# A change to a kernel

A Trainium2 kernel in raw Bass. Each change is traced through the code before it is run; then its result is given, and at the end why.

## The inputs

From the reference program:

~~~python
D_MODEL = 1024
BATCH = 1
SEQ = 256
DEPTH = 1
NSA_HEADS = 8
NSA_KV_GROUPS = 2
NSA_GROUP = NSA_HEADS // NSA_KV_GROUPS
NSA_HEAD_DIM = 64
ROPE_DIM = NSA_HEAD_DIM // 4
ROPE_THETA = 500000.0
CMP_BLOCK = 32
CMP_STRIDE = 16
CMP_HIDDEN = 256
SLC_BLOCK = 64
SLC_TOPK = 16
WINDOW = 512
Q_BLOCK = 128
RET_HEADS = 4
RET_QK_DIM = 128
RET_V_DIM = 256
RET_CHUNK = 128
RET_ROPE_THETA = 10000.0
D_FF = 2816
CONV_WIDTH = 3
EPS = 1e-6
NEG = -1e30
NSA_Q_W = NSA_HEADS * NSA_HEAD_DIM
NSA_KV_W = NSA_KV_GROUPS * NSA_HEAD_DIM
RET_QK_W = RET_HEADS * RET_QK_DIM
RET_V_W = RET_HEADS * RET_V_DIM
IN_SPLITS = (NSA_Q_W, 6 * NSA_KV_W, 3 * NSA_HEADS, RET_QK_W, RET_QK_W, RET_V_W, RET_V_W, 2 * D_MODEL)
IN_PROJ_W = sum(IN_SPLITS)
DEPTH_2 = 2
N_HEADS_A = 8
D_COMP_A = 32
D_V_A = 2 * D_COMP_A
WIDTH_A = N_HEADS_A * D_V_A
ROPE_DIMS = D_COMP_A // 4
WIDTH_B = 512
CONV_WIDTH_2 = 31
N_GROUPS_C = 4
GROUP_C = 128
WIDTH_C = N_GROUPS_C * GROUP_C
N_BRANCH = 3
def setup_inputs(seed=0):
    out = dict(first_inputs(seed))
    for name, value in second_inputs(seed + 1).items():
        if name != "x":
            out[name + "_2"] = value
    return out
def setup_inputs(seed=0):
    import zlib
    import numpy as np
    out = dict(_drawn_inputs(seed))
    spreads = {}
    factors = {'cmp_pe_k': 8.0,
     'cmp_pe_v': 8.0,
     'ret_gn_w': 6.322,
     'norm_ffn_w': 2.777,
     'ffn_conv_b': 4.691,
     'qnorm_g_2': 5.899,
     'knorm_g_2': 6.627,
     'lambda_q1_2': 8.0,
     'lambda_q2_2': 5.48,
     'subln_g_2': 6.386,
     'conv_b_2': 3.434,
     'conv_ln_g_2': 5.611,
     'conv_ln_b_2': 6.351,
     'b_gate_2': 8.0,
     'norm2_g_2': 3.185}
    for name, (base, spread) in spreads.items():
        noise = np.random.default_rng([zlib.crc32(name.encode()), seed]).standard_normal(out[name].shape)
        drawn = base * np.exp(spread * noise) if base else spread * noise
        out[name] = jnp.asarray(drawn.astype(out[name].dtype))
    for name, factor in factors.items():
        out[name] = (out[name] * factor).astype(out[name].dtype)
    return out
~~~

## The kernel

This version passes the check below. Parts that the changes do not touch are left out, as marked.

~~~python
import math
from contextlib import ExitStack
import numpy as np
import concourse.bass as bass
from concourse import mybir
F32 = mybir.dt.float32
R32 = mybir.dt.float32r
BF16 = mybir.dt.bfloat16
ALU = mybir.AluOpType
ACT = mybir.ActivationFunctionType
AXX = mybir.AxisListType.X
D = 1024
S = 256
# ... lines 14 to 86 left out
SEMAPHORES = (
    "pe_weights", "pe_turned", "pe_small", "act_hi", "act_out", "act_small", "dve_lo", "pool_lo", "dve_out", "dve_small",
    "pool_small", "d_raw0", "d_raw1", "d_raw2", "d_raw3", "d_raw4", "d_raw5", "d_x0", "d_x1", "d_x2", "d_x3", "d_small", "d_small2", "d_gain",
# ... lines 90 to 103 left out
    def wait_ge(self, sem, value):
        if self.passed.get(sem, 0) < value:
            self.passed[sem] = value
            self.op.wait_ge(SEM.get(sem), value)
SEM = {}
class Count:
    def __init__(self, known):
        self.known, self.value, self.now = known, {}, dict.fromkeys(SEMAPHORES, 0)
    def at(self, sem, *names, by=1):
        self.now[sem] += by
        self.name(sem, *names)
        return SEM.get(sem), by
# ... lines 116 to 119 left out
    def on(self, *name):
        return ("d_out", 0) if self.known is None else self.known[name]
# ... lines 122 to 131 left out
        before, self.holds[b], self.of[name] = self.holds[b], name, b
# ... lines 133 to 158 left out
def half(n):
    return slice(n * 512, n * 512 + 512)
def tok(tt):
    return slice(tt * 128, tt * 128 + 128)
# ... lines 163 to 169 left out
        for tt in range(2):
# ... lines 171 to 187 left out
    for tt in range(2):
# ... lines 189 to 207 left out
def place(nc, ctx):
    t = Tiles()
    base = 16640
    def at(name, kb, shape, dt=F32):
        n = int(np.prod(shape[1:])) * (2 if dt == BF16 else 4)
        assert base + int(kb * 1024) + n <= 229344, name
        return nc.alloc_sbuf_tensor_at(name, shape, dt, offset=base + int(kb * 1024))
# ... lines 215 to 231 left out
    n0 = p + 8
# ... lines 233 to 303 left out
    t.W2 = [at(f"W2{i}", y + 4 + i, [128, S]) for i in range(2)]
    t.WT = [at(f"WT{i}", y + 6 + 2 * i, [128, 2, S]) for i in range(2)]
    t.o2 = at("o2", y + 10, [128, 2, 512])
    t.csq = at("csq", y + 14, [128, 4, S])
    t.cv = at("cv", y + 20, [128, 4, S])
    t.mh.append(at("mh2", z, [128, 8, S], R32))
    t.ml.append(at("ml2", z + 8, [128, 8, S], R32))
    t.mg.append(at("mg2", z + 16, [128, 2, 2, 512]))
    t.osq = at("osq", y, [128, D])
    t.psum = ctx.enter_context(nc.psum_tensor("ps", [128, 8, 512], F32))
    t.ps = [t.psum[:, i, :] for i in range(8)]
    t.pb, t.sc, t.tp, t.ob = t.ps[0:4], t.ps[4:6], t.ps[6], t.ps[7]
    return t
def small(t, name):
    a, n = SOFF[name]
    return t.sm[:, a:a + n]
def weights(i, tile):
    kk = PLAN[i][4]
    return tile[:, 0:width(i)].rearrange("p (k n) -> p k n", k=kk)
NORMS = {"n0": ("in", None), "n1": ("mo", None), "n3": ("dn0", 3), "n4": ("out0", None),
         "n5": ("dn1", 5), "n6": ("out1", None)}
LATE = ("n1", "n4", "n6")
def sp_program(sp, t, ev, d):
    at, on = ev.at, ev.on
    offs = [0]
    for i in range(len(PLAN)):
        offs.append(offs[-1] + (0 if i in SUMS else 128 * width(i)))
    def load(sem, dst, src, *names):
        sp.op.dma_start(dst, src).then_inc(*at(sem, *names, by=16))
    def load_raw(i):
        if i >= NRAW:
            sp.wait_ge(*on("used", i - NRAW))
        src = d["in_w"][offs[i]:offs[i + 1]].rearrange("(p n) -> p n", p=128)
        if i < 3:
            for k in range(4):
                load(f"d_{('first', 'second', 'third')[i]}{k}", t.raw[i][:, half(k)], src[:, half(k)], ("raw", i, k))
            return
        load(f"d_raw{i % NRAW}", t.raw[i % NRAW][:, 0:width(i)], src, ("raw", i))
    def row(i):
        return d["in_rows"][i:i + 1, :].to_broadcast([128, D])
    def stack_k(l):
        for tt in range(2):
            sp.wait_ge(*on("free", ("k", l, "T", tt)))
        sp.wait_ge(*on("k rest zero", l))
        for j in range(4):
            for r, src in enumerate((t.kh, t.kh, t.kl)):
                load("d_k", t.kst[32 * r:32 * r + 32, j, :, :].bitcast(F32), src[32 * j:32 * j + 32, :, :].bitcast(F32),
                     *([("k stack", l)] * (j + r == 5)))
    def stack_q(l):
        for tt in range(2):
            sp.wait_ge(*on("free", ("q", l, "T", tt)))
        for j in range(4):
            for r, src in enumerate((t.qh, t.ql, t.qh)):
                load(f"d_q{j}", t.qst[32 * r:32 * r + 32, j:8:4, :, :].rearrange("p g c s -> p g (c s)").bitcast(F32),
                     src[32 * j:32 * j + 32, :, :].rearrange("p (g c) s -> p g (c s)", g=2).bitcast(F32),
                     *([("q stack", l, j)] * (r == 2)))
    def bias(l, j):
        n = GATES[j]
        load(f"d_bias{j % 2}", t.gain[:, half(j % 2)],
             d["in_bias"][l:l + 1, 512 * n:512 * n + 512].to_broadcast([128, 512]), ("gate bias", l, n))
# ... lines 364 to 370 stand in the diff
                load_x(tt, h)
        if i == 12:
            load("d_gain", t.gain[:, :], row(NORMS["n3"][1]), ("gain", "n3"))
        if i == 6:
            load("d_small2", t.sm[:, NEARLY:NSMALL], d["in_small"][:, NEARLY:NSMALL], ("small2",))
        if i == UNITS["up1_0"][0]:
            sp.wait_ge(*on("xn", "n3", 1, 1))
            load("d_gain", t.gain[:, :], row(NORMS["n5"][1]), ("gain", "n5"))
        if i == 8:
            sp.wait_ge(*on("squares", "n0", 1))
            load("d_dec", t.dec[:, :, :], d["in_dec"], ("dec",))
            load("d_ctab", t.ctab[:, :, :], d["in_ctab"], ("ctab",))
        if i == 30:
            sp.wait_ge(*on("pv", 15))
            load("d_gnw", t.gnw[:, :], row(7), ("gnw",))
        if i == 45:
            sp.wait_ge(*on("up starts", 0, "pe"))
            load("d_gf", t.gain_f[:, :], row(2), ("gain", "f3"))
        for l in range(2):
            if i == UNITS[f"xf{l}"][0]:
                sp.wait_ge(*on("q ends", l, "pe"))
                load("d_cs", t.csT[:, :, :], d["in_cs"], ("cs", l))
                load("d_cd", t.cdT[:, :, :], d["in_cd"], ("cd", l))
            if i == UNITS[f"v{l}"][0]:
                sp.wait_ge(*on("xn", ("n3", "n5")[l], 1, 1))
                bias(l, 0)
                bias(l, 1)
            for j in range(2, 6):
                if i == UNITS[f"g{l}_{GATES[j]}"][0]:
                    sp.wait_ge(*on("seeded", f"g{l}_{GATES[j - 2]}", 1))
                    bias(l, j)
            if i == UNITS[f"g{l}_{GATES[0]}"][1]:
                stack_k(l)
            if i == UNITS[f"g{l}_{GATES[1]}"][1]:
                stack_q(l)
        if i not in SUMS:
            load_raw(i)
    for tt, h in ((0, 0), (0, 1), (1, 0)):
        sp.wait_ge(*on("x", "dn2", tt, h))
        load("d_out", d["out"][tok(tt), half(h)], t.x[:, tt, half(h)])
    for piece in range(2):
        sp.wait_ge(*on("x", "dn2", 1, 1, piece))
        col = slice(512 + 256 * piece, 768 + 256 * piece)
        load("d_out", d["out"][tok(1), col], t.x[:, 1, col])
    sp.wait_ge(*ev.mine("d_out"))
def pe_program(pe, t, ev, pb):
    at, on = ev.at, ev.on
    ident = small(t, "ident")
    w2 = [small(t, n).rearrange("p (h d) -> p h d", h=2) for n in ("w2k", "w2v")]
    def take_bank(name):
        b, before = pb.take(name)
        if before:
            pe.wait_ge(*on("free", before))
        return b
    def signalled(ins, names, sem="pe_weights"):
        if names:
            ins.then_inc(*at(sem, *names))
    def mul3(o, sh, sl, mh, ml, start, stop, names=()):
        pe.op.matmul(o, sh, mh, start=start, stop=False, skip_group_check=True)
        pe.op.matmul(o, sh, ml, start=False, stop=False, skip_group_check=True)
# ... lines 431 to 433 left out
    def fixed_bank(name, b):
        before = pb.fix(name, b)
# ... lines 436 to 438 left out
    def turned(name, after, src, n, b=None):
# ... lines 440 to 445 left out
    def rows(u, hi, lo, data=()):
# ... lines 447 to 449 left out
        for what, i, k, kg, tt in rows_steps(u):
            if what == "mul":
# ... lines 452 to 461 left out
                mul3(t.pb[b[tt]][:, 0:n], hi[:, kg, tok(tt)], lo[:, kg, tok(tt)], wh[:, k, :], wl[:, k, :],
# ... lines 463 to 465 left out
    def feats(u, hi, lo, nk, data=None):
# ... lines 467 to 470 left out
        for p in range(pairs):
            for k in range(nk):
# ... lines 473 to 477 left out
                for f in range(2):
                    o = t.pb[b][:, f * S:f * S + S]
                    c = p * 256 + f * 128
                    first, last = k == 0 and f == 0, k == nk - 1
                    pe.op.matmul(o, wh[:, k, c:c + 128], hi[:, k, :], start=first, stop=False, skip_group_check=True)
                    pe.op.matmul(o, wh[:, k, c:c + 128], lo[:, k, :], start=False, stop=False, skip_group_check=True)
                    ins = pe.op.matmul(o, wl[:, k, c:c + 128], hi[:, k, :], start=False, stop=last,
                                       skip_group_check=True)
                if last:
                    ins.then_inc(*at("pe_weights", ("got", u, p), *([("used", i)] if p == pairs - 1 else [])))
                yield
    def short_rows(u, hi, lo):
        i = UNITS[u][0]
        wh, wl = weights(i, t.whi[i % NHI]), weights(i, t.wlo[i % NRAW])
        pe.wait_ge(*on("lo", i))
        for tt in range(2):
            b = take_bank((u, tt))
            for k in range(4):
                mul3(t.pb[b][:, :], hi[:, k, tok(tt)], lo[:, k, tok(tt)], wh[:, k, :], wl[:, k, :], k == 0, k == 3,
                     [("got", u, tt)] * (k == 3) + [("used", i)] * (tt and k == 3))
    def wide_feats(u, b, data, span=8):
        i = UNITS[u][0]
        wh, wl = weights(i, t.whi[i % NHI]), weights(i, t.wlo[i % NRAW])
        pe.wait_ge(*on("hi", i))
        for f in range(2):
            fixed_bank((u, f), b + f)
        for k0 in range(0, 8, span):
            ks = range(k0, k0 + span)
            pairs = [(k, t.ps[b + f], slice(f * 128, f * 128 + 128)) for k in ks for f in range(2)]
            for k in ks:
                for w in data(k):
                    pe.wait_ge(*on(*w))
            for k, o, c in pairs:
                pe.op.matmul(o[:, :], wh[:, k, c], t.hh[:, k, :, :], start=k == 0, stop=False, skip_group_check=True)
            yield
            if k0 == 0:
                pe.wait_ge(*on("lo", i))
            for k, o, c in pairs:
                ins = pe.op.matmul(o[:, 0:S], wl[:, k, c], t.hhi[:, k, :], start=False, stop=k == 7,
                                   skip_group_check=True)
            if ks[-1] == 7:
                ins.then_inc(*at("pe_weights", ("got", u, 0), ("used", i)))
            yield
    def norm_turned(norm, tt, halves=(0, 1)):
        for h in halves:
            turned(("xT", norm, tt, h), [("xn", norm, tt, h)], t.xn[tt][:, half(h)], 4, 4 + 2 * tt + h)
    def first_turned(tt, h):
        turned(("xT", "n0", tt, h), [("x", "in", tt, h)], t.x[:, tt, half(h)], 4, 4 + 2 * tt + h)
    def heads_turned(name, src, nblk, after, banks=None):
        for tt in range(2):
            for g in range(nblk // 4):
                turned((name, tt, g), [after(tt)], src[tt][:, half(g)], 4, banks and banks[tt])
    def x_turned(norm, tt, h):
        for k, n, b in late_groups(tt, h):
            turned(("xT", norm, tt, k), [("x", NORMS[norm][0], tt, h)], t.x[:, tt, k * 128:(k + n) * 128], n, b)
    def late_row(norm):
        for tt in range(2):
            pe.wait_ge(*on("rs wide", norm, tt))
        b = fixed_bank(("rsT", norm), 5)
        for tt in range(2):
            ins = pe.op.transpose(t.ps[b][:, tok(tt)], t.xn[tt][:, 0:128], ident)
        ins.then_inc(*at("pe_turned", ("rsT", norm)))
    def of_norm_feats(norm):
        return lambda k: [("h k", norm, tt, k) for tt in range(2)]
    def warm(n):
# ... lines 543 to 552 stand in the diff
        for kg in ks:
            i, k = UNITS["q"][kg // 4], kg % 4
            pe.wait_ge(*on("h k" if kind == "data" else "h hi", "n0", tt, kg))
            pe.wait_ge(*on("lo" if kind == "weights" else "hi", i, k))
            if kind == "uppers" and kg == 0:
                first[tt] = take_bank(("q", tt))
            a = (t.hlo if kind == "data" else t.hhi)[:, kg, tok(tt)]
            w = weights(i, (t.wlo if kind == "weights" else t.whi)[i])[:, k, :]
            ends = []
            if kg == 7 and kind == ("data" if tt else "weights"):
                ends.append(("got", "q", tt))
            if kind == "data" and tt and k == 3:
                ends.append(("used", i))
            signalled(pe.op.matmul(t.pb[first[tt]][:, :], a, w, start=kind == "uppers" and kg == 0, stop=bool(ends),
                                   skip_group_check=True), ends)
    def first_second(*ks):
        for kg in ks:
            first_rows(1, "uppers", kg)
            first_rows(1, "weights", kg)
        first_rows(1, "data", *ks)
    for kg in range(4):
        first_rows(0, "uppers", kg)
        first_rows(0, "data", kg)
        if kg:
            first_rows(0, "weights", kg - 1)
    first_turned(1, 0)
    first_rows(0, "weights", 3)
    first_turned(0, 1)
    first_second(0, 1, 2, 3)
    first_turned(1, 1)
    for kg in range(4, 8):
        first_rows(0, "uppers", kg)
        first_rows(0, "data", kg)
        if kg > 4:
            first_rows(0, "weights", kg - 1)
    first_rows(0, "weights", 7)
    first_second(4, 5, 6, 7)
    run(rows("kv1", *h))
    g = rows("kv2", *h)
    steps(g, 4)
    x2 = t.tp[:, :].rearrange("p (v g s) -> p v g s", v=2, g=2)
    pe.wait_ge(*on("free", ("xT", "n0", 1, 0)))
    for tt in range(2):
        pe.wait_ge(*on("free", ("kv1", tt)))
    for kv in range(2):
        for gr in range(2):
            for tt in range(2):
                for par in range(2):
                    src = t.qkv[tt][:, 512 + kv * 128 + gr * 64:512 + kv * 128 + gr * 64 + 64]
                    sel = ident.rearrange("p (s e) -> p e s", e=2)[:, par, :]
                    product(x2[par * 64:par * 64 + 64, kv, gr, tt * 64:tt * 64 + 64], src, sel,
                            names=[("x2",)] * (kv + gr + tt + par == 4))
    run(g)
    g = rows("qr", *h)
    steps(g, 5)
    def q_turned(tt):
        src = t.qs[tt][:, :, :, :].rearrange("p h a d -> p (h a d)").bitcast(F32)
        for h in range(2):
            turned(("qT", tt, h), [("q lo", tt), ("Sw",)], src[:, half(h)], 4, 4 + 2 * tt + h)
    for tt in range(2):
# ... lines 613 to 670 left out
    for tt in range(2):
# ... lines 672 to 695 left out
        tt, hd = units[u]
# ... lines 697 to 718 left out
        tt, hd = units[u]
# ... lines 720 to 731 left out
        for tt in range(2):
# ... lines 733 to 780 left out
    def mixed_turned(u, f, tt):
        src = t.mg[0][:, tt, half(f)] if u == "mo" else t.mg[1][:, f, tt, :]
        turned(("mixT", u, f, tt), [("merged", u, f, tt)], src, 4, 4 + 2 * tt + f)
    for tt in range(2):
        pe.wait_ge(*on("free", ("oaT", tt, 0)))
    short_rows("ya0", t.oah, t.oal)
    for tt in range(2):
        for g in range(2):
            turned(("orT", tt, g), [("orr gated", tt)], t.orr[tt][:, half(g)], 4, 4 + 2 * tt + g)
    short_rows("ya1", t.oah, t.oal)
    for tt in range(2):
# ... lines 792 to 796 left out
    for tt in range(2):
# ... lines 798 to 841 left out
        for tt in range(2):
            part(0, range(4), tt)
            mixed_turned(u, 1, tt)
        for tt in range(2):
# ... lines 846 to 854 left out
    def ffn(n, norm, after):
        ev.name("pe_turned", ("up starts", n, "pe"))
# ... lines 857 to 867 left out
        def down(i, k, kg, tt, hf, ends=()):
# ... lines 869 to 874 left out
            mul3(t.ps[banks[tt, hf]][:, :], t.ghi[:, kg, tok(tt)], t.glo[:, kg, tok(tt)], wh[:, k, half(hf)],
                 wl[:, k, half(hf)], kg == 0, kg == NFT - 1, ends)
# ... lines 877 to 927 left out
        for tt in range(2):
# ... lines 929 to 932 left out
    def layer(l, norm):
# ... lines 934 to 948 left out
        for n, tt in ((1, 1), (2, 1), (3, 0), (3, 1)):
            part(n, range(4), tt)
        ev.name("pe_weights", ("q ends", l, "pe"))
        pb.keep(("conv", l), 3)
# ... lines 953 to 985 left out
                    hd, tt = n // 2, n % 2
                    pe.wait_ge(*on("W2", l, n))
                    if tt == 0:
                        pe.wait_ge(*on("WT", l, hd - 1) if hd else on("fr", l, 3))
                    for k in range(2):
                        ins = pe.op.transpose(t.tp[:, k * 256 + tt * 128:k * 256 + tt * 128 + 128],
                                              t.W2[n % 2][:, k * 128:k * 128 + 128], ident)
                    ins.then_inc(*at("pe_turned", ("W2T", l, n)))
                if u >= 4 and u % 2 == 0:
                    hd = (u - 4) // 2
                    pe.wait_ge(*on("WT", l, hd))
                    if hd == 0:
                        pe.wait_ge(*on("fr", l, 3))
                    if hd == 4:
                        pe.wait_ge(*on("o2", l, 3))
                    for tt in range(2):
                        for k in range(2):
                            product(t.ob[:, (tt * 4 + hd % 4) * 64:(tt * 4 + hd % 4) * 64 + 64],
                                    t.WT[hd % 2][:, k, tok(tt)], t.v2[k][:, hd * 64:hd * 64 + 64], k == 0, k == 1,
                                    [("pv2", l, hd)] * (tt + k == 2))
                if u < 16:
                    hd, tt = u // 2, u % 2
                    pe.wait_ge(*on("k stack", l))
                    pe.wait_ge(*on("q stack", l, hd % 4))
                    pe.wait_ge(*on("q rest zero", l))
                    pe.wait_ge(*on("W2", l, u - 2) if u >= 2 else on("T12", l, 2 + u))
                    for c in range(2):
                        product(t.sc[u % 2][:, c * S:c * S + S], t.qst[:, hd, c, tok(tt)],
                                t.kst[:, hd % 4, hd // 4 * 2 + c, :], names=[("scores2", l, u)] * c)
                yield
        def after_attention():
            pe.wait_ge(*on("W2", l, 14))
            pe.wait_ge(*on("W2", l, 15))
            pe.wait_ge(*on("cv added", l))
            product(t.sc[0][:, 0:S], small(t, "ones"), t.csq[:, 0, :], names=[("cv sum", l)])
            yield 5
            pe.wait_ge(*on("cv sq added", l))
            for tt in range(2):
                product(t.sc[1][:, tt:tt + 1], t.csq[:, 0, tok(tt)], small(t, "ones")[:, 0:1],
                        names=[("cv var", l)] * tt)
            yield 4
            for tt in range(2):
                pe.wait_ge(*on("cv rs", l, tt))
                product(t.sc[0][:, tok(tt)], t.W2[tt][:, 0:128], ident, names=[("cv rsT", l)] * tt)
            heads_turned(("at", l), [t.o2[:, tt, :] for tt in range(2)], 4, lambda tt: ("o2 normed", l), (6, 7))
            yield 3
        back = chain(*[rows(f"g{l}_{n}", *h) for n in GATES],
                     *[rows(f"pc{l}_{f}", t.frh, t.frl, [("fr", l, 3)]) for f in range(2)])
        weave(chain(fourier(), attention(), after_attention()), back, 2)
        run(back)
        ev.name("pe_turned", ("attention ends", l, "pe"))
        pb.give_back(3)
        for f in range(2):
            run(rows(f"pa{l}_{f}", t.ath, t.atl, [("free", (("at", l), tt, 0)) for tt in range(2)]))
        run(rows(f"pb{l}_0", t.cvh, t.cvl, [("cv split", l)]))
        g = rows(f"pb{l}_1", t.cvh, t.cvl)
        steps(g, 2)
        for tt in range(2):
            mixed_turned(f"out{l}", 0, tt)
        run(g)
        to_x(f"out{l}", 1, f"n{4 + 2 * l}")
# ... lines 1047 to 1055 stand in the diff
    def first_splits(i, *ks):
        for k in ks:
            act.wait_ge(*on("raw", i, k))
            act.op.activation(t.whi[i][:, half(k)], t.raw[i][:, half(k)], ACT.Copy).then_inc(
                *at("act_hi", ("hi", i, k), *([("hi", i)] if k == 3 else [])))
        upto[0] = i + 1
    def splits(last):
        while upto[0] <= min(last, len(PLAN) - 1):
            i = upto[0]
            upto[0] += 1
            act.wait_ge(*on("raw", i))
            if i >= NHI:
                act.wait_ge(*on("used", i - NHI))
            c = split_columns(i)
            act.op.activation(t.whi[i % NHI][:, c], t.raw[i % NRAW][:, c], ACT.Copy).then_inc(
                *at("act_hi", ("hi", i)))
    def rows(u, out=None):
        for what, i, _, _, tt in rows_steps(u):
            if what == "take":
                splits(i + AHEAD)
            elif what == "out" and out:
                out(tt)
            elif what == "step":
                yield
    def feats(u, nk, out=None):
        i = UNITS[u][0]
        splits(i + AHEAD)
        for p in range(len(PLAN[i][2]) // 256):
            for k in range(nk):
                if k == nk - 1 and out:
                    out(p)
                yield
    def copied(name, dst, src, got=None, scale=1.0):
        act.wait_ge(*on(*(got or name)))
        act.op.activation(dst, src, ACT.Copy, scale=scale).then_inc(*at("act_out", ("free", name)))
    def copied_rows(u, dst, after=(), scale=None):
        def out(tt):
            for w in after:
                act.wait_ge(*on(*w))
            n = dst(tt).shape[-1]
            copied((u, tt), dst(tt), bank((u, tt))[:, 0:n], ("got", u, tt), scale(tt) if scale else 1.0)
        return out
    def first_scale(tt):
        act.wait_ge(*on("rs", "n0", tt))
        return st[:, 6 + tt:7 + tt]
    def query_scale(tt):
        act.wait_ge(*on("rs eighth", tt))
        return st[:, 28 + tt:29 + tt]
    def turned_out(name, dst):
        copied(name, dst, bank(name)[:, :].rearrange("p (k s) -> p k s", k=4))
    def upper(name, dst, src, *after):
        for w in after:
            act.wait_ge(*on(*w))
        act.op.activation(dst, src, ACT.Copy).then_inc(*at("act_small", name))
    def norm_squares(norm, tt, after=(), halves=(0, 1)):
        stage = NORMS[norm][0]
        for w in after:
            act.wait_ge(*on(*w))
        for h in halves:
            act.wait_ge(*on("x", stage, tt, h))
            act.op.activation(t.xn[tt][:, half(h)], t.x[:, tt, half(h)], ACT.Square, scale=1.0 / 32,
                              accum_out=st[:, 2 * tt + h:2 * tt + h + 1]).then_inc(
                *at("act_small", *([("squares", norm, tt)] * h)))
    def pair_squares(tt):
        act.wait_ge(*ev.mine("act_small"))
        for h in range(2):
            act.wait_ge(*on("x", "dn0", tt, h))
            act.op.activation(t.dump[:, 2 * h, :], t.x[:, tt, half(h)], ACT.Square, scale=1.0 / 32,
                              accum_out=st[:, 2 * tt + h:2 * tt + h + 1]).then_inc(*at("act_small"))
            act.wait_ge(*on("gained", tt, h))
            act.op.activation(t.dump[:, 2 * h + 1, :], t.xn[tt][:, half(h)], ACT.Square, scale=1.0 / 32,
# ... lines 1127 to 1157 left out
        for tt in range(2):
# ... lines 1159 to 1168 left out
    for tt in range(2):
# ... lines 1170 to 1176 left out
    for tt in range(2):
# ... lines 1178 to 1195 left out
    for tt in range(2):
# ... lines 1197 to 1202 left out
        ps = bank(("Hs",))[:, kv * 64:kv * 64 + 64].rearrange("p (h c) -> p h c", h=2)[:, :, 0:30]
# ... lines 1204 to 1222 left out
    for tt in range(2):
# ... lines 1224 to 1233 left out
        tt, hd = units[u]
# ... lines 1235 to 1252 left out
        for tt in range(2):
# ... lines 1254 to 1268 left out
    def value_out(u, dst, after, scale=None):
        both = copied_rows(u, dst, after, scale)
# ... lines 1271 to 1274 left out
        after = [("kr", "rot", tt) for tt in range(2)] if n == 0 else [("pv", 15)]
# ... lines 1276 to 1285 left out
    def retention():
        for n in range(14):
            if n == 2:
                act.wait_ge(*on("free", ("sg1", 0)))
                act.wait_ge(*on("free", ("sg0", 0)))
                act.wait_ge(*ev.mine("act_out"))
# ... lines 1292 to 1295 left out
    act.wait_ge(*ev.mine("act_out"))
# ... lines 1297 to 1308 left out
        for tt in range(2):
# ... lines 1310 to 1398 left out
    def layer(l, norm):
# ... lines 1400 to 1426 left out
        for tt in range(2):
# ... lines 1428 to 1440 left out
        def sigmoids(k):
            for n in waiting[:k]:
                act.wait_ge(*ev.mine("act_out"))
# ... lines 1444 to 1447 left out
        def seed(k):
# ... lines 1449 to 1452 left out
            act.op.activation(bank(name)[:, :], t.gain[:, half((k - 3) // 2 % 2)], ACT.Copy).then_inc(
# ... lines 1454 to 1533 left out
        run(rows(f"pb{l}_0"))
        g = rows(f"pb{l}_1")
# ... lines 1536 to 1543 left out
def pool_program(pool, t, ev, pb):
    at, on = ev.at, ev.on
# ... lines 1546 to 1559 left out
    pool.wait_ge(*ev.mine("pool_small"))
# ... lines 1561 to 1565 left out
    def split(i):
        pool.wait_ge(*on("raw", i))
        pool.wait_ge(*on("hi", i))
        for k in range(4):
            pool.op.tensor_tensor(t.wlo[i % NRAW][:, half(k)], t.raw[i % NRAW][:, half(k)],
                                  t.whi[i % NHI][:, half(k)].bitcast(F32), ALU.subtract).then_inc(
                *at("pool_lo", *([("lo", i)] if k == 3 else [])))
    for tt in range(2):
        norm_power("n0", tt)
    for tt in range(2):
# ... lines 1576 to 1580 left out
    for tt in range(2):
# ... lines 1582 to 1591 left out
    for tt in range(2):
# ... lines 1593 to 1602 left out
    def normed_and_roped(l, w, tt):
# ... lines 1604 to 1607 left out
        pool.wait_ge(*ev.mine("pool_small"))
        pool.op.tensor_tensor(q, q, bc(rs, [128, 16, 32], 2), ALU.mult).then_inc(*at("pool_small"))
        pool.wait_ge(*ev.mine("pool_small"))
# ... lines 1611 to 1619 left out
        pool.wait_ge(*ev.mine("pool_small"))
        pool.op.tensor_tensor(v, a, b, ALU.add).then_inc(*at("pool_small", (w, l, "roped", tt)))
    def layer(l, norm, norm_before_ffn):
# ... lines 1623 to 1628 left out
        for w, stack in (("k", t.kst), ("q", t.qst)):
            for tt in range(2):
                normed_and_roped(l, w, tt)
            pool.wait_ge(*ev.mine("pool_small"))
            pool.op.memset(stack[96:128, :, :, :].bitcast(F32), 0.0).then_inc(
                *at("pool_small", (f"{w} rest zero", l)))
            pool.wait_ge(*ev.mine("pool_small"))
# ... lines 1636 to 1647 left out
        for tt in range(2):
# ... lines 1649 to 1651 left out
    def g_sums(n, c):
# ... lines 1653 to 1658 left out
        pool.wait_ge(*ev.mine("pool_small"))
        less(s5, a21, a22)
        less(s7, a11, a21)
        pool.wait_ge(*ev.mine("pool_small"))
        less(s6, a11, s5)
        pool.wait_ge(*ev.mine("pool_small"))
# ... lines 1665 to 1672 left out
def dve_program(dve, t, ev, pb):
    at, on = ev.at, ev.on
    st = t.st
    upto = [0]
    def bank(name):
        return t.ps[pb.find(name)]
    def pair(name):
        return bank(name)[:, :].rearrange("p (f s) -> p f s", f=2)
    def await_own(sem="dve_small"):
        dve.wait_ge(*ev.mine(sem))
    def first_splits(i, *ks):
        for k in ks:
            dve.wait_ge(*on("raw", i, k))
            dve.wait_ge(*on("hi", i, k))
            dve.op.tensor_tensor(t.wlo[i][:, half(k)], t.raw[i][:, half(k)], t.whi[i][:, half(k)].bitcast(F32),
# ... lines 1688 to 1715 left out
        for what, i, _, _, tt in rows_steps(u):
# ... lines 1717 to 1734 left out
    def lower(names, dst, src, hi, after, sem="dve_out"):
        dve.wait_ge(*on(*after))
        dve.op.tensor_tensor(dst, src, hi.bitcast(F32), ALU.subtract).then_inc(*at(sem, *names))
    def copied(names, dst, src, *after):
        for w in after:
            dve.wait_ge(*on(*w))
        dve.op.tensor_copy(dst, src).then_inc(*at("dve_out", *names))
    def value_out(u, dst, after):
        def out(tt):
            if tt == 0:
                copied([("free", (u, 0))], dst, bank((u, 0))[:, 0:dst.shape[-1]], ("got", u, 0), *after)
        return out
    def first_value_out(u, dst, after):
        def out(tt):
            if tt == 0:
                for w in (("got", u, 0), *after):
                    dve.wait_ge(*on(*w))
                dve.op.tensor_scalar(dst, bank((u, 0))[:, 0:dst.shape[-1]], st[:, 6:7], None, ALU.mult).then_inc(
                    *at("dve_out", ("free", (u, 0))))
        return out
    def norm_mean(norm, tt):
        dve.wait_ge(*on("squares", norm, tt))
        dve.op.tensor_scalar(st[:, 4 + tt:5 + tt], st[:, 2 * tt:2 * tt + 1], st[:, 2 * tt + 1:2 * tt + 2], EPS,
                             ALU.add, ALU.add).then_inc(*at("dve_small", ("mean", norm, tt)))
    def norm_scaled(norm, tt):
        dst, rs = t.xn[tt], st[:, 6 + tt:7 + tt]
        dve.wait_ge(*on("rs", norm, tt))
        dve.wait_ge(*on("gain", norm))
        src = t.x[:, tt, :]
        if norm == "n3":
            src, rs = dst, st[:, 25 + 2 * tt:26 + 2 * tt]
        for h in range(2):
            dve.op.scalar_tensor_tensor(dst[:, half(h)], src[:, half(h)], rs, t.gain[:, half(h)], ALU.mult,
                                        ALU.mult).then_inc(*at("dve_small", ("xn", norm, tt, h)))
    def gained(tt, h):
        await_own("dve_out")
        dve.wait_ge(*on("gain", "f3"))
        dve.op.tensor_tensor(t.xn[tt][:, half(h)], t.x[:, tt, half(h)], t.gain_f[:, half(h)], ALU.mult).then_inc(
            *at("dve_small", ("gained", tt, h)))
    def start_mean(norm, tt):
        if norm != "n3":
            norm_mean(norm, tt)
            return
        a, b = (st[:, 20 + 2 * tt + j:21 + 2 * tt + j] for j in range(2))
        dve.wait_ge(*on("squares", norm, tt))
        dve.op.tensor_scalar(a, st[:, 2 * tt:2 * tt + 1], st[:, 2 * tt + 1:2 * tt + 2], EPS, ALU.add, ALU.add).then_inc(
            *at("dve_small"))
        dve.op.tensor_scalar(b, st[:, 16 + 2 * tt:17 + 2 * tt], st[:, 17 + 2 * tt:18 + 2 * tt], None, ALU.add).then_inc(
            *at("dve_small"))
        await_own()
        dve.op.scalar_tensor_tensor(b, a, EPS, b, ALU.mult, ALU.add).then_inc(*at("dve_small", ("mean", norm, tt)))
    def first_result(tt):
        for h in range(2):
            xs = t.x[:, tt, half(h)]
            dve.op.scalar_tensor_tensor(xs, xs, st[:, 24 + 2 * tt:25 + 2 * tt], t.gain_f[:, half(h)], ALU.mult,
                                        ALU.mult).then_inc(*at("dve_small", ("x", "f3", tt, h)))
    def norm_lower(norm, tt):
        for h in range(2):
            name = ("xT", norm, tt, h)
            blk = slice(h * 4, h * 4 + 4)
            lower([("h", norm, tt, h), ("free", name)], t.hlo[:, blk, tok(tt)],
# ... lines 1796 to 1804 stand in the diff
                *at("dve_out", ("h k", "n0", tt, k), *([("h", "n0", tt, h), ("free", name)] if j == 3 else [])))
    def late_lower(norm, tt, h):
        gains = small(t, "gcol")[:, 8 * LATE.index(norm):8 * LATE.index(norm) + 8]
        for first, n, _ in late_groups(tt, h):
            name = ("xT", norm, tt, first)
            dve.wait_ge(*on("h hi", norm, tt, first + n - 1))
            for j in range(n):
                k = first + j
                dve.op.scalar_tensor_tensor(t.hlo[:, k, tok(tt)], bank(name)[:, j * 128:j * 128 + 128],
                                            gains[:, k:k + 1], t.hhi[:, k, tok(tt)].bitcast(F32), ALU.mult,
                                            ALU.subtract).then_inc(
                    *at("dve_out", ("h k", norm, tt, k), *([("free", name)] * (j == n - 1))))
    def late_wide(norm):
        norm_mean(norm, 1)
        for tt in range(2):
            dve.wait_ge(*on("rs", norm, tt))
            dve.op.tensor_copy(t.xn[tt][:, 0:128], st[:, 6 + tt:7 + tt].to_broadcast([128, 128])).then_inc(
                *at("dve_small", ("rs wide", norm, tt)))
    def heads_lower(name, nblk, dlo, dhi):
        for tt in range(2):
            for g in range(nblk // 4):
                blk = slice(g * 4, g * 4 + 4)
                lower([("free", (name, tt, g))], dlo[:, blk, tok(tt)],
                      bank((name, tt, g))[:, :].rearrange("p (k s) -> p k s", k=4), dhi[:, blk, tok(tt)],
                      (name, "hi", tt, g))
    dve.wait_ge(*on("small"))
    dve.op.tensor_copy(t.idb[:, :], small(t, "ident")).then_inc(*at("dve_small", ("idb",)))
    dve.op.tensor_tensor(t.sel[:, 0:30], small(t, "ident")[0:64, 0:30], small(t, "ident")[0:64, 32:62],
                         ALU.add).then_inc(*at("dve_small", ("sel",)))
    first_lower(0, 0)
    first_splits(0, 0, 1, 2, 3)
    first_lower(1, 0)
    first_lower(0, 1)
    first_splits(1, 0, 1, 2, 3)
    first_lower(1, 1)
    first_splits(2, 0, 1, 2, 3)
    for tt in range(2):
        norm_mean("n0", tt)
    def rs_eighth(tt):
        dve.wait_ge(*on("rs", "n0", tt))
        dve.op.tensor_scalar(st[:, 28 + tt:29 + tt], st[:, 6 + tt:7 + tt], 0.125, None, ALU.mult).then_inc(
            *at("dve_small", ("rs eighth", tt)))
    rs_eighth(0)
    def rope(v, tables, tmp1, tmp2, shape, name):
        cosb, sinb = tables
        hs = [*shape[:-1], 8]
        lo, hi = (tuple([slice(None)] * (len(shape) - 1) + [slice(a, a + 8)]) for a in (0, 8))
        await_own()
        dve.op.tensor_tensor(tmp1, v, cosb.to_broadcast(shape), ALU.mult).then_inc(*at("dve_small"))
        dve.op.tensor_tensor(tmp2[lo], v[hi], sinb[lo].to_broadcast(hs), ALU.mult).then_inc(*at("dve_small"))
        dve.op.tensor_tensor(tmp2[hi], v[lo], sinb[hi].to_broadcast(hs), ALU.mult).then_inc(*at("dve_small"))
        await_own()
        dve.op.tensor_tensor(v, tmp1, tmp2, ALU.add).then_inc(*at("dve_small", name))
    ropen = small(t, "ropen").rearrange("p (t a n) -> p t a n", t=2, a=2)
    gt = st[:, 64:112].rearrange("p (t n) -> p t n", t=2)
    def q_out(tt):
        dve.wait_ge(*on("free", ("q", tt)))
        tmp1, tmp2 = (st[:, o:o + 128].rearrange("p (h d) -> p h d", h=8) for o in (128, 256))
        rope(t.qkv[tt][:, 0:512].rearrange("p (h d) -> p h d", h=8)[:, :, 0:16],
             [ropen[:, tt, j, :].unsqueeze(1) for j in range(2)], tmp1, tmp2, [128, 8, 16], ("q roped", tt))
    def kv2_out(tt):
# ... lines 1866 to 1878 left out
    for tt in range(2):
# ... lines 1880 to 1904 left out
            dve.op.tensor_tensor(a, ps, bc(t.ctab[:, tt, 0:128], [128, 4, 128], 1), ALU.mult).then_inc(*at("dve_out"))
# ... lines 1906 to 1911 left out
                dve.op.tensor_tensor(a, a, b, ALU.add).then_inc(*at("dve_out", ("qr", "rot", tt)))
        return out
    dve.wait_ge(*on("ctab"))
    for tt in range(2):
# ... lines 1916 to 1935 left out
    for tt in range(2):
# ... lines 1937 to 1982 left out
        tt, hd = units[u]
# ... lines 1984 to 1994 left out
        tt, hd = units[u]
# ... lines 1996 to 2015 left out
        for tt in range(2):
# ... lines 2017 to 2069 left out
        for tt in range(2):
# ... lines 2071 to 2077 left out
    def ya_out(f):
        splits(UNITS[f"ya{f}"][0] + AHEAD)
        dve.wait_ge(*on("gm sigmoid", f))
        for tt in range(2):
            name = (f"ya{f}", tt)
            dve.wait_ge(*on("got", *name))
            dve.op.tensor_tensor(t.mg[0][:, tt, half(f)], bank(name)[:, :], t.gm[f][:, tt, :], ALU.mult).then_inc(
# ... lines 2085 to 2087 left out
        for tt in range(2):
# ... lines 2089 to 2092 left out
    def yb_out(f):
        def out(tt):
            name, g, m = (f"yb{f}", tt), t.gm[2 + f][:, tt, :], t.mg[0][:, tt, half(f)]
            dve.wait_ge(*on("got", *name))
            dve.wait_ge(*on("gm sigmoid", 2 + f))
            dve.op.tensor_tensor(g, bank(name)[:, :], g, ALU.mult).then_inc(*at("dve_out", ("free", name)))
# ... lines 2099 to 2117 left out
    def add_to_x(stage, tt, h, group, got):
        dve.wait_ge(*on(*got))
        xs = t.x[:, tt, half(h)]
# ... lines 2121 to 2202 left out
    def sevens_added(n):
        def x(tt, hf):
            return t.x[:, tt, half(hf)]
        def added(dst, a, b, op=ALU.add, names=()):
            dve.op.tensor_tensor(dst, a, b, op).then_inc(*at("dve_out", *names))
# ... lines 2208 to 2235 left out
    def layer(l, norm):
# ... lines 2237 to 2262 left out
        def conv_some(n):
            for f, j in todo[:n]:
                acc = t.pb[3][:, (f % 2) * S:(f % 2) * S + S]
                if (f, j) == (0, 0):
                    dve.wait_ge(*on("free", pb.find(("conv", l))))
# ... lines 2268 to 2279 left out
                tap[f % 2] = ev.mine("dve_small")
# ... lines 2281 to 2308 left out
        for tt in range(2):
# ... lines 2310 to 2335 left out
        def combine(u):
# ... lines 2337 to 2342 left out
            factor = ev.mine("dve_small")
# ... lines 2344 to 2376 left out
        def after_attention():
            conv_some(len(todo))
            ev.name("dve_small", ("free", ("conv", l)))
# ... lines 2380 to 2384 left out
            z = (1 - li) ** 2
            dve.wait_ge(*on("cv sum", l))
            dve.op.scalar_tensor_tensor(t.cv[:, :, :], bc(t.sc[0][:, 0:S], [128, 4, S], 1), -1.0 / 512, t.cv[:, :, :],
                                        ALU.mult, ALU.add).then_inc(*at("dve_small", ("cv centred", l)))
            dve.wait_ge(*on("o2 sq", l))
            dve.op.tensor_reduce(ss, t.osq[:, :].rearrange("p (g d) -> p g d", d=64), AXX, ALU.add).then_inc(
                *at("dve_small"))
            await_own()
            dve.op.tensor_scalar(ss, ss, 1.0 / 64 / z, EPS / z, ALU.mult, ALU.add).then_inc(
                *at("dve_small", ("o2 mean", l)))
            dve.wait_ge(*on("cv sq", l))
            blocks_added(t.csq, ("cv sq added", l))
            dve.op.tensor_tensor(o16, o16, bc(subg, [128, 16, 64], 1), ALU.mult).then_inc(*at("dve_small"))
            await_own()
            dve.wait_ge(*on("o2 rs", l))
            dve.op.tensor_tensor(o16, o16, bc(rs, [128, 16, 64], 2), ALU.mult).then_inc(
                *at("dve_small", ("o2 normed", l)))
            yield 2
            dve.wait_ge(*on("cv var", l))
            dve.op.tensor_scalar(st[:, 272:274], t.sc[1][:, 0:2], 1.0 / 512, EPS, ALU.mult, ALU.add).then_inc(
                *at("dve_small", ("cv mean", l)))
            dve.wait_ge(*on("cv rstd", l))
            for tt in range(2):
                dve.op.tensor_copy(t.W2[tt][:, 0:128], st[:, 274 + tt:275 + tt].to_broadcast([128, 128])).then_inc(
                    *at("dve_small", ("cv rs", l, tt)))
            yield 7
            heads_lower(("at", l), 4, t.atl, t.ath)
            dve.wait_ge(*on("cv rsT", l))
            dve.op.tensor_tensor(t.cv[:, :, :], t.cv[:, :, :], bc(t.sc[0][:, 0:S], [128, 4, S], 1), ALU.mult).then_inc(
                *at("dve_small", ("cv scaled", l)))
            yield 3
            run(back)
            lower([("cv split", l)], t.cvl[:, :, :], t.csq[:, :, :], t.cvh[:, :, :], ("cv hi", l))
        def branch_out(b, f):
            def out(tt):
                name = (f"p{'abc'[b]}{l}_{f}", tt)
                g, m = t.gm2[:, 2 * b + f, tt, :], t.mg[1][:, f, tt, :]
                dve.wait_ge(*on("got", *name))
                dve.wait_ge(*on("gate", l, 2 * b + f))
                dve.op.tensor_tensor(m if b == 2 else g, bank(name)[:, :], g, ALU.mult).then_inc(
                    *at("dve_out", ("free", name)))
                if b == 1:
                    await_own("dve_out")
                    dve.wait_ge(*on("two merged", l, f, tt))
                    dve.op.tensor_tensor(m, m, g, ALU.add).then_inc(*at("dve_small", ("merged", f"out{l}", f, tt)))
            return out
        back = chain(*[rows(f"g{l}_{n}") for n in GATES],
                     *[rows(f"pc{l}_{f}", branch_out(2, f)) for f in range(2)])
        weave(chain(fourier(), attention(), after_attention()), back, 2)
        run(back)
        for f in range(2):
            run(rows(f"pa{l}_{f}", branch_out(0, f)))
        run(rows(f"pb{l}_0", branch_out(1, 0)))
        g = rows(f"pb{l}_1", branch_out(1, 1))
        steps(g, 1)
        mixed_lower(f"out{l}", 0)
        run(g)
        mixed_lower(f"out{l}", 1)
        to_x(f"out{l}", f"n{4 + 2 * l}")
        ffn(l + 1, f"n{4 + 2 * l}", None if l else "n5")
    layer(0, "n3")
# ... lines 2446 to 2452 stand in the diff
def program(nc, d):
    ctx = ExitStack()
    with ctx:
        t = place(nc, ctx)
        SEM.clear()
        told, turns = Count(None), Banks(None)
        programs({n: Engine(Rehearsal()) for n in ("pe", "act", "dve", "pool", "sp")}, t, told, turns, d)
        for name in SEMAPHORES:
            SEM[name] = ctx.enter_context(nc.semaphore(name))
        ev = Count(told.value)
        ops = {"pe": nc.tensor, "act": nc.scalar, "dve": nc.vector, "pool": nc.gpsimd, "sp": nc.sync}
        programs({n: Engine(op) for n, op in ops.items()}, t, ev, Banks(turns.of), d)
        assert ev.value == told.value
def _pack(arrays):
    parts = []
    for name, layer, cs, k0, kk in PLAN:
        if name is None:
            continue
        w = arrays[name][layer]
        b = w[k0 * 128:(k0 + kk) * 128, :][:, np.asarray(cs)]
        parts.append(np.ascontiguousarray(b.reshape(kk, 128, len(cs)).transpose(1, 0, 2)).reshape(-1))
    return np.concatenate(parts)
def _small(a):
    f = np.float32
    sm = np.zeros((128, NSMALL), f)
    def put(name, v):
        o, n = SOFF[name]
        v = np.asarray(v)
        v = v.reshape(v.shape[0], -1)
        assert v.shape[1] == n, (name, v.shape)
        sm[:v.shape[0], o:o + n] = v
    def every(v):
        return np.broadcast_to(np.asarray(v).reshape(1, -1), (128, np.asarray(v).size))
    put("ident", np.eye(128, dtype=f))
    put("ones", np.ones((128, 128), f))
    put("mhalf", np.full((128, 16), -0.5, f))
    put("gain0", a["norm_mix_w"][0].reshape(8, 128).T)
    def rope(dim, theta):
        half = dim // 2
        inv = np.power(f(theta), -np.arange(half, dtype=f) / f(half)).astype(f)
        ang = (np.arange(S, dtype=f)[:, None] * inv[None, :]).astype(f).astype(np.float64)
        c, s = np.cos(ang).astype(f), np.sin(ang).astype(f)
        t = np.stack([np.concatenate([c, c], 1), np.concatenate([-s, s], 1)], 1)
        return t.reshape(2, 128, 2, dim).transpose(1, 0, 2, 3)
    put("ropen", rope(16, 500000.0))
    put("rope4", rope(8, 500000.0))
    ctab = np.ascontiguousarray(rope(128, 10000.0).reshape(128, 2, 256))
    seen = (np.arange(16)[None, :] * 16 + 31 <= np.arange(S)[:, None])
    put("madd", np.where(seen, 0.0, NEG).astype(f).reshape(2, 128, 16).transpose(1, 0, 2))
    put("m01", seen.astype(f).reshape(2, 128, 16).transpose(1, 0, 2))
    put("bm", (np.arange(120)[:, None] // 15 == np.arange(8)[None, :]).astype(f))
    put("w2k", np.tile(a["cmp_w2_k"][0].reshape(2, 128, 1, 64), (1, 1, 2, 1)).transpose(1, 0, 2, 3))
    put("w2v", a["cmp_w2_v"][0].reshape(2, 128, 64).transpose(1, 0, 2))
    put("pe", np.stack([a[n][0].reshape(16, 128).T for n in ("cmp_pe_k", "cmp_pe_v")], 1))
    fc = np.concatenate([a["ffn_conv_w"][0], a["ffn_conv_b"]], 0)
    put("fconv", fc.reshape(4, 2, NFT, 128).transpose(3, 2, 1, 0))
    put("gcol", np.stack([a["norm_ffn_w"][0], a["norm2_g_2"][0], a["norm2_g_2"][1]]).reshape(3, 8, 128)
        .transpose(2, 0, 1))
    put("lam", every(np.stack([a[n] for n in ("lambda_q1_2", "lambda_k1_2", "lambda_q2_2", "lambda_k2_2")], 1)))
    put("qkg", every(np.stack([a["qnorm_g_2"], a["knorm_g_2"]], 1)))
    put("subg", every(a["subln_g_2"]))
# ... lines 2514 to 2527 left out
def kernel(**inputs):
# ... lines 2529 to 2536 left out
    arrays = {"in_w": _pack(a), "in_small": sm, "in_rows": rows, "in_bias": a["b_gate_2"],
              "in_x": np.ascontiguousarray(a["x"][0])}
# ... lines 2539 to 2546 left out
~~~

## The check

Each version is built for the chip and then run in the instruction-level simulator with its race detector on. The run must end, and the outputs must be finite and agree with the reference within bounds. A version can fail by a data race, a semaphore race, a deadlock, NaN or inf, wrong values, a read of memory that it has not written, or a refusal by the build. The simulator fills memory that was never written with NaN and refuses most reads of bytes that still belong to an earlier tile. The race detector takes semaphore waits and drains, with what follows from them, as order. Queue order serves between TensorE's matmuls and transposes, except in the row-tile case below; on another engine it does not order a compute instruction's write after an earlier compute instruction's read, whatever the distance. It also counts as data races, when nothing orders them, two engines on one PSUM bank and 32-partition quadrant, reads included; two matmuls from different row tiles of one tiling mode into one bank and quadrant; and two Pool instructions in which different Q7 cores both read or both write the same 16 partitions, the cores being counted from each operand's start partition. A wait on an engine's compute instruction covers its earlier compute instructions. Most reads of SBUF or PSUM bytes last written under another tensor's name are refused, padding included.

## Change 1, to the kernel above

~~~diff
--- before.py
+++ after.py
@@ -364,7 +364,6 @@
     def load_x(tt, h):
         load(f"d_x{2 * tt + h}", t.x[:, tt, half(h)], d["in_x"][tok(tt), half(h)], ("x", "in", tt, h))
     load("d_small", t.sm[:, 0:NEARLY], d["in_small"][:, 0:NEARLY], ("small",))
-    load_x(0, 0)
     for i in range(len(PLAN)):
         if i == 1:
             for tt, h in ((1, 0), (0, 1), (1, 1)):
@@ -543,10 +542,10 @@
         for _ in range(n):
             pe.op.matmul(t.ob[:, 0:128], t.zero[:, :], t.zero[:, :], start=True, stop=True, skip_group_check=True)
     pe.wait_ge(*on("zero"))
-    warm(28)
+    warm(22)
     pe.wait_ge(*on("small"))
     first_turned(0, 0)
-    warm(34)
+    warm(17)
     h = t.hhi, t.hlo
     first = {}
     def first_rows(tt, kind, *ks):
@@ -1047,9 +1046,10 @@
         ffn(l + 1, f"n{4 + 2 * l}", None if l else "n5")
     layer(0, "n3")
     layer(1, "n5")
-def act_program(act, t, ev, pb):
+def act_program(act, t, ev, pb, d):
     at, on = ev.at, ev.on
     st = t.st
+    act.op.dma_start(t.x[:, 0, half(0)], d["in_x"][tok(0), half(0)]).then_inc(*at("d_x0", ("x", "in", 0, 0), by=16))
     def bank(name):
         return t.ps[pb.find(name)]
     upto = [0]
@@ -1796,9 +1796,9 @@
                   bank(name)[:, :].rearrange("p (k s) -> p k s", k=4), t.hhi[:, blk, tok(tt)], ("h hi", norm, tt, h))
     def first_lower(tt, h):
         name = ("xT", "n0", tt, h)
-        dve.wait_ge(*on("h hi", "n0", tt, 4 * h + 3))
         for j in range(4):
             k = 4 * h + j
+            dve.wait_ge(*on("h hi", "n0", tt, k))
             dve.op.scalar_tensor_tensor(t.hlo[:, k, tok(tt)], bank(name)[:, j * 128:j * 128 + 128],
                                         small(t, "gain0")[:, k:k + 1], t.hhi[:, k, tok(tt)].bitcast(F32), ALU.mult,
                                         ALU.subtract).then_inc(
@@ -2446,7 +2446,7 @@
     layer(1, "n5")
 def programs(engines, t, ev, pb, d):
     pe_program(engines["pe"], t, ev, pb)
-    act_program(engines["act"], t, ev, pb)
+    act_program(engines["act"], t, ev, pb, d)
     dve_program(engines["dve"], t, ev, pb)
     pool_program(engines["pool"], t, ev, pb)
     sp_program(engines["sp"], t, ev, d)
~~~

### Trace

1. The hunks in order.
- `sp_program`: `load_x(0, 0)` goes; SP no longer increments `d_x0`.
- `pe_program`: `warm(28)` becomes 22, `warm(34)` becomes 17; dummy matmuls into `t.ob`, bank 7.
- `act_program`: takes `d` and issues the load of `t.x[:, 0, half(0)]` first, `d_x0` +16, name `("x","in",0,0)`.
- `first_lower`: one wait on `("h hi","n0",tt,4*h+3)` becomes four waits on `("h hi","n0",tt,k)`; bank `4 + 2*tt + h`, `t.hhi`, `t.hlo`.
- `programs`: passes `d` on.

2. The moved load. Is it legal from ScalarE? The Trainium skill, "DMA: Bandwidth & Descriptors", states that a DMA issued from ACT is HWDGE like one from SP, and that casts need GpSimd. Source and destination are those of `load_x(0, 0)`, 128 tokens by 512 columns, so no cast is added. The removed call carried no wait.

3. Semaphore `d_x0`. `load_x` uses `d_x{2*tt+h}`: (1,0) gives `d_x2`, (0,1) `d_x1`, (1,1) `d_x3`. Among the printed lines only the ScalarE DMA increments `d_x0`, so 16 means all bytes landed. The readers wait for it: `first_turned` passes `[("x","in",tt,h)]` and `norm_squares` has `act.wait_ge(*on("x", stage, tt, h))`. The rehearsal records the name whichever program issues it. The DMA precedes every ScalarE wait, so no cycle forms. Closed.

4. `warm`. Each matmul has `start=True, stop=True` on `t.zero` and increments nothing, so no count shifts. Bank 7 is next written by `first_turned(1, 1)` (4 + 2 + 1 = 7), another TensorE instruction on the same queue. Only timing moves.

5. Names in the new waits. `("h hi","n0",tt,k)` for k = 0..7 must exist. `first_rows` waits `on("h k" if kind == "data" else "h hi", "n0", tt, kg)` for every kg from 0 to 7 and both tt, so a name exists per block and the lookup succeeds.

6. Who produces "h hi" for n0? The lines are left out (1127 to 1195). The printed evidence: VectorE, in `lower`, `late_lower` and `first_lower`, forms bank times gain minus `hhi`, waiting on a "hi" name; `upper` on ScalarE copies a source into a high part. GpSimd cannot read PSUM, TensorE writes only PSUM, and VectorE's printed program runs from `dve.wait_ge(*on("small"))` to `first_lower(0, 0)` with only the `idb` and `sel` writes. So ScalarE writes `t.hhi[:, k, tok(tt)]`, and the transposed x lies only in the bank `("xT","n0",tt,h)`, which it must read.

7. Data dependence per block. At j, VectorE reads `t.hhi[:, k, tok(tt)]` after the wait on block k: ordered. The transposes are covered through ScalarE's own wait before its first copy. Values are therefore sound block by block.

8. Do two engines now share a bank? Run `first_lower(0, 0)`, bank 4, a whole 512-column fp32 bank on 128 partitions, all four quadrants. Let ScalarE's four copies reach counts c+1..c+4 or further apart.
- Before: wait for block 3, which covers blocks 0 to 2; VectorE's reads of columns 0:128 to 384:512 all follow ScalarE's last read.
- After, j = 0: wait for block 0 only; VectorE reads bank 4 columns 0:128. ScalarE's reads for blocks 1, 2, 3 (columns 128:512) are not covered.
- j = 1, 2: likewise against blocks 2 and 3, then 3.
- j = 3: wait for block 3; clean.

9. Does ScalarE wait on VectorE between its copies? That would need waits on `("h k","n0",0,k)` between them. In the passing version those increments came only after block 3's "h hi", so such a wait would have deadlocked; and the diff adds none to `act_program`. Nothing orders VectorE's j = 0 read with ScalarE's later reads.

10. Could all four names sit on one increment? One `activation` over the bank would make the change void. Against it: `gain0` is used as `[:, k:k + 1]`, one per-partition column for each block, so the scaled copy takes one instruction for each k, and TensorE consumes "h hi" block by block. The exact increments are in the omitted lines.

11. The rule. The Trainium skill, "PSUM — Partial Sum Buffer", states that a ScalarE read and a VectorE read of one bank and quadrant collide even at disjoint columns. The check counts the same, "reads included". The pattern repeats in `first_lower(1, 0)` bank 6, `(0, 1)` bank 5, `(1, 1)` bank 7.

12. Weighing. The DMA move, the `d_x0` count and the shorter warm-ups close. The per-block wait leaves ScalarE's reads of blocks 1 to 3 of bank 4 unordered against VectorE's read of block 0, a missing order on every schedule, met at the first `first_lower(0, 0)`. The run is expected to stop there with a PSUM bank conflict reported as a data race.

Verdict before the run: it fails with a data race (chance of passing: 6 in 100).

### Result

The version failed with a data race.

~~~text
PsumBankConflict: PSUM bank conflict (core 0): DVE READ(ps) and the earlier Activation READ(ps) both use PSUM bank 4, partitions 0-31, and nothing orders them: the earlier instruction is Activation instruction #5 and engine DVE is only synchronized with Activation instructions through #2.
Prior Instruction I-7409 : ACT Activation out=[dt.float32r@hh_66_set+1536:[[4096, 128], [1, 128]]] in=[dt.float32@ps_set+2432:[[4096, 128], [1, 128]], 0, dt.float32@sm_68_set+147:[[1848, 128], [1, 1]], 0] func=ActivationFunctionType.Copy  update:S[act_small]++1
Current Instruction I-9236 : DVE TensorScalarPtr wait:S[act_small]>=1 out=[dt.float32r@hh_66_set+256:[[4096, 128], [1, 128]]] in=[dt.float32@ps_set+2048:[[4096, 128], [1, 128]], dt.float32@sm_68_set+144:[[1848, 128], [1, 1]], dt.float32@hh_66_set:[[4096, 128], [1, 128]]] op0=AluOpType.mult reverse0=False op1=AluOpType.subtract reverse1=False apply_transpose=False is_tensor_scalar_addr=False is_scalar_tensor_tensor=True is_tensor_tensor_scan=False negate_second_output=False  update:S[dve_out]++1
~~~

## Trying a fix

Steps 8 and 11 of the trace found this. I-9236 is VectorE's j = 0 instruction of `first_lower(0, 0)`, waiting for `act_small` 1; I-7409 is ScalarE's scaled copy of the last block, ps+2432 against ps+2048, both in bank 4. A repair must put every VectorE read after block 3's copy, in all four calls.

~~~diff
--- before.py
+++ after.py
@@ -1797,7 +1797,7 @@
     def first_lower(tt, h):
         name = ("xT", "n0", tt, h)
+        dve.wait_ge(*on("h hi", "n0", tt, 4 * h + 3))
         for j in range(4):
             k = 4 * h + j
-            dve.wait_ge(*on("h hi", "n0", tt, k))
             dve.op.scalar_tensor_tensor(t.hlo[:, k, tok(tt)], bank(name)[:, j * 128:j * 128 + 128],
                                         small(t, "gain0")[:, k:k + 1], t.hhi[:, k, tok(tt)].bitcast(F32), ALU.mult,
~~~

The wait for block `4 * h + 3` covers ScalarE's earlier copies, so all its reads of the bank precede VectorE's first read, in each of the four calls. No count changes. The load on ScalarE and the shorter `warm` runs stay. The remaining risk is a fault in the moved load that the first message hid; steps 2 to 4 found none: `d_x0` has one printed producer and its readers wait by name. Chance of passing: 94 in 100.

The patched version passed the check.

The run confirms that the hoisted wait orders the two engines in the simulator (not run on a chip). It cures the fault and gives up the overlap of VectorE's reads with ScalarE's later copies, one part of the change; the moved load and `warm` counts stay. "A repair must put every VectorE read after block 3's copy" is too strong: ScalarE waiting for each VectorE read before its next copy would order them too. No run tested the calls separately, and the ScalarE copies that the wait must cover stand in left-out lines.

## Why change 1 failed

The deciding rule, in the check and in the Trainium skill, "PSUM — Partial Sum Buffer", is that accesses by two engines to one bank and quadrant collide when nothing keeps them apart in time, read against read included, even at disjoint columns. Before the change, the single wait on `4 * h + 3` ahead of the loop protected these reads.

On a chip the harm comes whenever the reads overlap (not run): the page reports status 1004 and mostly wrong data for colliding readers.

The trace in hindsight. Steps 8 and 11 decided the case, and both hold. Steps 6 and 10 rested on left-out ScalarE lines. Step 6 is wrong on one detail: `lower` subtracts the high part from its source without a gain; only `late_lower` and `first_lower` multiply by one. Its conclusion does not rest on that. The message bears out the conclusions of both steps: the ScalarE copy it names covers 128 columns, takes a one-column scale from `sm_68_set` and increments `act_small` by one. Step 9's claim of no order is confirmed for this pair. The repeats in banks 6, 5 and 7 (step 11) are not shown by the message. The patched version keeps the moved DMA and `warm` counts, bearing out steps 2 to 4 in the simulator.

To carry over. When one wait before a loop of PSUM accesses is split into per-block waits, check whether the awaited engine still reads or writes the same bank and quadrant, at any columns, with nothing ordering it against the loop. Per-block data order does not keep ScalarE and VectorE off one bank.
